# A change to a kernel

A Trainium2 kernel in raw Bass. Each change is traced through the code before it is run; then its result is given, and at the end why.

## The inputs

From the reference program:

~~~python
D_MODEL = 1024
BATCH = 1
SEQ = 512
DEPTH = 2
GRID_W = 64
CTX_LEN = 256
EPS = 1e-6
ROPE_BASE = 10000.0
Q_BLOCK = 128
NEG_INF = -1e30
A_HEADS = 4
A_NOPE = 128
A_ROPE = 64
A_V = 128
A_Q_RANK = 256
A_KV_RANK = 128
B_HEADS = 8
B_KV_HEADS = 2
B_HD = 64
WINDOW = 128
C_HEADS = 4
C_DK = 64
C_DV = 128
C_DECAY_RANK = 16
C_DECAY_TEMP = 16.0
C_CHUNK = 64
D_HEADS = 4
D_KV_HEADS = 2
D_HD = 128
N_BRANCH = 4
BRANCH_W = 512
D_FF = 4 * D_MODEL
A_COLS = A_Q_RANK + A_KV_RANK + A_ROPE
B_COLS = (B_HEADS + 2 * B_KV_HEADS) * B_HD
C_COLS = 2 * C_HEADS * C_DK + 2 * C_HEADS * C_DV + 2 * C_DECAY_RANK
D_COLS = (D_HEADS + 2 * D_KV_HEADS) * D_HD
GATE_COLS = N_BRANCH * D_MODEL
IN_SPLITS = (A_COLS, B_COLS, C_COLS, D_COLS, GATE_COLS)
IN_COLS = A_COLS + B_COLS + C_COLS + D_COLS + GATE_COLS
kernel_name = 'hybrid_parallel_mixer_flow_block'
_drawn_inputs = setup_inputs
def setup_inputs(seed: int = 0) -> dict:
    key = jax.random.key(seed)
    ks = jax.random.split(key, 24)
    f32 = jnp.float32
    L, D = DEPTH, D_MODEL
    def nrm(k, shape, scale):
        return jax.random.normal(k, shape, f32) * scale
    def gain(k, shape):
        return 1.0 + 0.05 * jax.random.normal(k, shape, f32)
    return {
        'x': nrm(ks[0], (BATCH, SEQ, D), 1.0),
        'c': nrm(ks[1], (BATCH, D), 1.0),
        'ctx': nrm(ks[2], (BATCH, CTX_LEN, D), 1.0),
        'c_ctx': nrm(ks[3], (D,), 1.0),
        'ada_w': nrm(ks[4], (L, D, 6 * D), 0.5 * D ** -0.5),
        'ada_b': nrm(ks[5], (L, 6 * D), 0.01),
        'norm1_w': gain(ks[6], (L, D)),
        'norm2_w': gain(ks[7], (L, D)),
        'w_in': nrm(ks[8], (L, D, IN_COLS), D ** -0.5),
        'mla_q_norm_w': gain(ks[9], (L, A_Q_RANK)),
        'mla_w_uq': nrm(ks[10], (L, A_Q_RANK, A_HEADS * (A_NOPE + A_ROPE)), A_Q_RANK ** -0.5),
        'mla_kv_norm_w': gain(ks[11], (L, A_KV_RANK)),
        'mla_w_ukv': nrm(ks[12], (L, A_KV_RANK, A_HEADS * (A_NOPE + A_V)), A_KV_RANK ** -0.5),
        'swa_sink': nrm(ks[13], (L, B_HEADS), 1.0),
        'gla_w_decay': nrm(ks[14], (L, 2, C_DECAY_RANK, C_HEADS * C_DK), C_DECAY_RANK ** -0.5),
        'gla_b_decay': nrm(ks[15], (L, 2, C_HEADS * C_DK), 0.01),
        'gla_norm_w': gain(ks[16], (L, C_DV)),
        'gqa_q_norm_w': gain(ks[17], (L, D_HD)),
        'gqa_k_norm_w': gain(ks[18], (L, D_HD)),
        'w_branch': nrm(ks[19], (L, N_BRANCH, BRANCH_W, D), BRANCH_W ** -0.5),
        'w_o': nrm(ks[20], (L, D, D), D ** -0.5),
        'mlp_w1': nrm(ks[21], (L, D, D_FF), D ** -0.5),
        'mlp_w2': nrm(ks[22], (L, D_FF, D), D_FF ** -0.5),
        'final_norm_w': gain(ks[23], (D,)),
    }
def setup_inputs(seed=0):
    import zlib
    import numpy as np
    out = dict(_drawn_inputs(seed))
    spreads = {}
    factors = {'norm1_w': 3.5,
     'mla_q_norm_w': 8.0,
     'mla_kv_norm_w': 8.0,
     'swa_sink': 64.0,
     'gla_b_decay': 8.0,
     'gla_norm_w': 7.152,
     'gqa_q_norm_w': 8.0,
     'gqa_k_norm_w': 8.0}
    for name, (base, spread) in spreads.items():
        noise = np.random.default_rng([zlib.crc32(name.encode()), seed]).standard_normal(out[name].shape)
        drawn = base * np.exp(spread * noise) if base else spread * noise
        out[name] = __import__('jax').numpy.asarray(drawn.astype(out[name].dtype))
    for name, factor in factors.items():
        out[name] = (out[name] * factor).astype(out[name].dtype)
    return out
~~~

## The kernel

This version passes the check below. Parts that the changes do not touch are left out, as marked.

~~~python
import numpy as np
import concourse.bass as bass
from concourse import mybir
from contextlib import ExitStack, contextmanager
P = 128
D_MODEL, SEQ, CTX, DEPTH, GRID_W = 1024, 512, 256, 2, 64
T = SEQ + CTX
KT = D_MODEL // P
NB, LB = T // P, SEQ // P
EPS, ROPE_BASE, NEG_INF = 1e-6, 10000.0, -1e30
A_HEADS, A_NOPE, A_ROPE, A_V, A_Q_RANK, A_KV_RANK = 4, 128, 64, 128, 256, 128
B_HEADS, B_KV, B_HD, WINDOW = 8, 2, 64, 128
# ... lines 13 to 29 left out
BRANCH_INDEX = {"A": 0, "B": 1, "C": 2, "D": 3}
# ... lines 31 to 36 left out
PROJ = {
    "C": [("r", h) for h in range(4)] + [("misc", 0), ("q", 0), ("q", 1), ("k", 0), ("k", 1)] + [("v", h) for h in range(4)],
# ... lines 39 to 48 left out
LATER_GATES = ({"C": LEVEL_GATES + 5 * WHOLE_GATES[0], "A": 3, "B": 8, "D": 4},
               {"C": LEVEL_GATES + 5 * WHOLE_GATES[1], "A": 2, "B": 5, "D": 3})
# ... lines 51 to 57 left out
    def __init__(self, sem, unit=1, half=False, credit=0):
        self.sem, self.unit, self.half, self.credit = sem, unit, half, credit
# ... lines 60 to 64 left out
    def next(self, sig, n=1):
        if self.turn is None:
            self.taken[sig] = self.taken.get(sig, 0) + n
            return self.taken[sig] * sig.unit + sig.credit
        self.body[sig] = self.body.get(sig, 0) + n
        first = (self.taken.get(sig, 0) + self.body[sig]) * sig.unit + sig.credit
        return self.turn * (self.per_turn(sig) * sig.unit) + first
# ... lines 72 to 94 left out
    def next(self, slot, sig):
        free = self.last(slot)
        self.declared[sig] = self.declared.get(sig, 0) + 1
        self.held[slot] = (sig.sem, self.declared[sig] + sig.credit)
        return free
    def job_before_last(self, counts, x, sig):
        before = self.declared.get(sig, 0) + sig.credit - 1 + x
# ... lines 102 to 106 left out
def build(nc, w_ada, w8, w_gate, w_merge, xT, cvec, cols_d, small_d, wdec_d, tabs_d, const_d, glamask_d, winmask_d, out):
# ... lines 108 to 110 left out
    with ctx:
# ... lines 112 to 210 left out
        job_done = sig("job_done")
# ... lines 212 to 215 left out
        ff_read = sig("ff_read", credit=2)
# ... lines 217 to 219 left out
        x_saved, out_saved = sig("x_saved", unit=16), sig("out_saved", unit=16)
# ... lines 221 to 228 left out
        copied, r_read, tr_done = sig("copied"), sig("r_read"), sig("tr_done")
# ... lines 230 to 249 left out
        def col(layer, name, k=0):
# ... lines 251 to 275 left out
        def outputs(branch, layer):
            return C_HEADS if branch == "C" else sum(t["last"] for t in attention_tiles(branch, layer))
# ... lines 278 to 286 left out
        def later_steps(branch, layer, hooks):
            n = LEVEL_GATES if branch == "C" else LATER_GATES[layer][branch]
# ... lines 289 to 304 left out
        EARLY = next(n for n, (kind, j) in enumerate(PROJ["C"]) if kind == "v")
        EARLY_COPIES = sum(kind != "r" for kind, _ in PROJ["C"][:EARLY])
# ... lines 307 to 314 left out
        QS = rows("QS", R_X, B_HEADS, f32r)
        KS = [rows(f"KS{k}", R_S + k, 1, f32r) for k in range(3)] + [rows("KS3", R_S + 12, 1, f32r)]
        K_HIGH, K_LOW = [KS[0][:, 0, :], KS[1][:, 0, :]], [KS[2][:, 0, :], KS[3][:, 0, :]]
        QT = [SS[:, 3 + k, :] for k in range(3)]
        KD = at("KD", [2, T], f32, (R_X + 4) * ROW)
        VT = {"C": [XS[:, 4, :], XS[:, 5, :]], "B": [SS[:, 6, :], SS[:, 6, :]], "D": [XS[:, 6, :], XS[:, 7, :]]}
# ... lines 321 to 354 left out
        def proj_slot_at(branch, n, p):
            return 1 if branch == "C" and n == 2 else 2 * p
# ... lines 357 to 475 left out
        def _(pool):
# ... lines 477 to 485 left out
            def tables(b, layer):
                if b == "C":
# ... lines 488 to 496 left out
            for layer in range(DEPTH):
# ... lines 498 to 501 left out
                else:
                    pool.wait_ge(ff_read.sem, w.next(ff_read, 2 * FF_GROUPS * KT))
                    pool.dma_start(x_kept, X[:, :, :]).then_inc(x_saved.sem, 16)
                    pool.wait_ge(x_saved.sem, w.next(x_saved))
                tables("C", layer)
# ... lines 507 to 513 left out
                for b, after in zip(BRANCHES, BRANCHES[1:] + "M"):
                    if b == "C":
                        pool.wait_ge(copied.sem, w.next(copied, COPIES["C"] + (OTHER_COPIES if layer else 0)))
# ... lines 517 to 528 left out
                    if after != "M":
                        pool.wait_ge(gate_ready.sem, w.next(gate_ready, {"C": 2, "A": KT - 2 - SMALL_PIECES + GATES_FIRST}.get(b, KT)))
# ... lines 531 to 545 left out
        def _(pe):
# ... lines 547 to 737 left out
            def project(branch, nq):
                plan = PROJ[branch]
                for n in range(len(plan) + 1):
                    if n < len(plan):
                        kind = plan[n][0]
                        narrow = kind in ("r", "q", "cq")
                        if branch == "C" and n == 0:
# ... lines 745 to 751 left out
                        elif branch != "C" or n != 1:
# ... lines 753 to 758 left out
                    if branch == "C" and n == EARLY:
# ... lines 760 to 762 left out
                    kind, j = plan[n - 1]
# ... lines 764 to 766 left out
                    if kind == "v":
                        pe.wait_ge(copied.sem, slots.declared[copied] - (n < len(plan)))
# ... lines 769 to 778 left out
                    if branch == "D" and n >= 2 and plan[n - 2][0] in "qk":
                        pe.wait_ge(normed.sem, w.next(normed))
                        rotate(1 + 2 * (n % 2), rotated(branch, *plan[n - 2]))
            def branch_c(layer, nq):
                nc_q = nq // P
                pe.wait_ge(copied.sem, w.next(copied, COPIES["C"] - EARLY_COPIES))
                chain_begins()
                steps = later_steps("C", layer, C_HEADS * (len(LEVELS) + 1))
# ... lines 787 to 985 left out
            def merge(branch, layer, nq, groups):
                held = {"C": 1, "B": nq // P}.get(branch, 2 if nq == T else 1)
# ... lines 988 to 1011 left out
                    for x in range(KT):
                        hidden(x, loop)
                    for x in range(KT):
                        back(x, loop)
                group("first")
                p = jobs[0] % 2
                with w.loop(FF_GROUPS - 2, 2 * KT):
                    group("loop")
                jobs[0] += (FF_GROUPS - 3) * 2 * KT
                slots.after_loop(ff_read, (FF_GROUPS - 2) * 2 * KT, (2 * p, 2 * (1 - p)))
                group("last")
            pe.wait_ge(consts_in.sem, w.next(consts_in, 3))
            pe.wait_ge(init_done.sem, w.next(init_done))
            pe.wait_ge(cs_ready.sem, w.next(cs_ready))
            for layer in range(DEPTH):
                nq = queries(layer)
                if layer == 0:
                    first_modulation(0)
                    norm_sum(T)
                    first_columns(0)
                    for c in range(1, FIRST_PIECES - 1):
                        first_modulation(c)
                        first_columns(c)
                for b in BRANCHES:
                    if b in "BD":
                        pe.wait_ge(tab_in.sem, w.next(tab_in))
                    project(b, nq)
                    if b == "C":
                        branch_c(layer, nq)
                    if b == "A":
                        branch_a(nq)
                    if b == "B":
                        pe.wait_ge(split_low.sem, w.next(split_low, B_SPLITS))
                        pe.wait_ge(masks_split.sem, w.next(masks_split))
                    if b in "BD":
                        pe.wait_ge(copied.sem, w.next(copied, COPIES[b] - (b == "B")))
                        pe.wait_ge(roped.sem, w.next(roped, sum(kind != "v" for kind, _ in PROJ[b])))
                    if b != "C":
                        attention(b, layer)
                    merge(b, layer, nq, outputs(b, layer))
                for k in range(KT - 1):
                    job(Mh, Ml, nq, x_updated, per_k=m_low if k == 0 else None)
                last_job(Mh, Ml, nq, x_updated)
                mlp(nq)
        @block.scalar
        def _(act):
            w = Counts(act)
            jobs = [0]
            kept = [0]
            def done(ins):
                ins.then_inc(act_own.sem, 1)
                act.wait_ge(act_own.sem, w.next(act_own))
            def high(n, layer=None):
                p, layer = n % 2, jobs[0] // N_JOBS if layer is None else layer
                act.wait_ge(raw_full[p].sem, w.next(raw_full[p]))
                size, to = SIZES[layer][n], wh[home(layer * N_JOBS + n)]
                act.activation(to[:, 0:size, :], raw[p][:, 0:size, :], ACT.Copy).then_inc(high_done.sem, 1)
            def square(k, n, lo=0):
                if (k == 2 or k >= 4) and lo == 0:
                    act.wait_ge(part_summed.sem, w.next(part_summed))
# ... lines 1072 to 1078 stand in the diff
                    between()
                if square_before is not None:
                    act.wait_ge(x_updated.sem, w.next(x_updated))
                    square(*square_before)
                act.wait_ge(job_done.sem, w.next(job_done))
                jobs[0] += 1
                return n % 2
            def rsqrt(src, n, dim, rstd, sums_to_take=1):
                act.wait_ge(sum_done.sem, w.next(sum_done, sums_to_take))
                act.activation(rstd[:, 0:n], src[:, 0:n], ACT.Ln, scale=1.0 / dim, bias=epsc[:, 0:1]).then_inc(ln_read.sem, 1)
                act.wait_ge(ln_read.sem, w.next(ln_read))
                act.activation(rstd[:, 0:n], rstd[:, 0:n], ACT.Exp, scale=-0.5).then_inc(rstd_ready.sem, 1)
            def later_begins():
                n = jobs[0] % N_JOBS
                high(n + 1)
            def later_out(layer, part):
                if part == last_part(layer):
                    act.wait_ge(job_done.sem, w.next(job_done))
                    jobs[0] += 1
                else:
                    act.wait_ge(part_done.sem, w.next(part_done))
                if part == 0 and kept[0] > 0:
                    act.wait_ge(logits_saved.sem, 16 * kept[0])
                dst, src = (logits_out[:, 0:SEQ], later[:, 0:SEQ]) if part == 0 else (logits_out[:, SEQ:T], later[:, 0:CTX])
                act.activation(dst, src, ACT.Copy).then_inc(logits_copied.sem, 1)
                if part == last_part(layer):
                    kept[0] += 1
            def whole_latents_out(layer, i):
                if layer:
                    act.wait_ge(job_done.sem, w.next(job_done))
                    jobs[0] += 1
                else:
                    act.wait_ge(part_done.sem, w.next(part_done))
                if kept[0] > 0:
                    act.wait_ge(logits_saved.sem, 16 * kept[0])
                act.activation(logits_out[:, 0:SEQ], level_at[i], ACT.Copy).then_inc(logits_copied.sem, 1)
            def whole_over(layer, more):
                if layer == 0:
                    act.wait_ge(job_done.sem, w.next(job_done))
                    jobs[0] += 1
                    act.activation(logits_out[:, SEQ:T], beside[:, 0:CTX], ACT.Copy).then_inc(logits_copied.sem, 1)
                kept[0] += 1
                later_high(more)
            def later_high(more):
                if more:
                    n = (jobs[0] + 1) % N_JOBS
                    high(n)
            def first_norm(n, gain, shift_at):
                act.wait_ge(part_summed.sem, w.next(part_summed))
                rsqrt(slot[1], n, D_MODEL, tmp[:, 2, :])
                high(0)
                high(1)
                for k in range(KT):
                    if k == KT - 2:
                        high(2)
                    if k % 2 == 0:
                        act.wait_ge(gain_ready.sem, w.next(gain_ready))
                    act.wait_ge(scaled.sem, w.next(scaled))
                    for lo, hi, side in sides(n):
                        done(act.activation(tmp[:, k % 2, lo:hi], tmp[:, k % 2, lo:hi], ACT.Identity,
                                            scale=gain[:, k, side:side + 1], bias=mod[:, shift_at + k, side:side + 1]))
                    act.activation(Hh[:, k, 0:n], tmp[:, k % 2, 0:n], ACT.Copy).then_inc(h_high.sem, 1)
            def norm(n, shift_at, updated, wave=False):
# ... lines 1142 to 1171 left out
                for i, piece in enumerate(pieces[:KT] if wave else pieces):
                    if i == (6 if wave else 2):
                        rstd_of(1)
                    if piece[0] == KT - 2 and piece[1] == 0:
                        high(n_job + 2)
# ... lines 1177 to 1180 left out
                    for piece in pieces[KT:]:
                        high_part(piece)
                return context_parts
            def decays(layer, h):
                act.wait_ge(z_done.sem, w.next(z_done))
                done(act.activation(diff[0][:, 0:T], decay_slot(h)[:, 0:T], ACT.Abs, bias=col(layer, "c_bias", h)))
                done(act.activation(diff[0][:, 0:T], diff[0][:, 0:T], ACT.Exp, scale=-1.0))
                act.activation(diff[0][:, 0:T], diff[0][:, 0:T], ACT.Ln, bias=1.0).then_inc(abs_ready.sem, 1)
            def project(branch, layer, nq, context_parts=None):
                plan = PROJ[branch]
                def copy_out(n, kind, j, s):
                    nn = nq if kind in ("r", "q", "cq") else T
                    if kind == "r":
                        act.activation(QY[:, j, 0:nn], s[:, 0:nn], ACT.Sigmoid).then_inc(sil_ready.sem, 1)
                    elif kind == "misc":
                        act.activation(misc, s[:, 0:T], ACT.Copy).then_inc(copied.sem, 1)
                    elif branch == "C" and kind in "qk":
                        dst, scale = (qq, C_DK ** -0.5) if kind == "q" else (kk, 1.0)
                        for half in range(2):
                            for copy in range(2):
                                ins = act.activation(dst[copy * C_DK:(copy + 1) * C_DK, 2 * j + half, 0:nn],
                                                     s[half * C_DK:(half + 1) * C_DK, 0:nn], ACT.Copy, scale=scale)
                        ins.then_inc(copied.sem, 1)
                    elif kind == "v":
                        act.activation(VT[branch][j % 2], s[:, 0:T], ACT.Copy).then_inc(copied.sem, 1)
                    elif branch == "A":
                        act.activation(SQ["A"][n % 2][:, 0:nn], s[:, 0:nn], ACT.Square).then_inc(squared.sem, 1)
                        act.activation(XS[:, j if kind == "cq" else 2, 0:nn], s[:, 0:nn], ACT.Copy).then_inc(copied.sem, 1)
                    elif branch == "B":
                        if n >= 3:
                            act.wait_ge(split_low.sem, w.next(split_low))
                        act.activation(rotated("B", kind, j)[:, 0:nn], s[:, 0:nn], ACT.Copy).then_inc(copied.sem, 1)
                    else:
                        act.activation(SQ["D"][n % 2][:, 0:nn], s[:, 0:nn], ACT.Square).then_inc(squared.sem, 1)
                        act.activation(QY[:, j, 0:nn] if kind == "q" else KD[:, j, 0:nn], s[:, 0:nn], ACT.Copy).then_inc(copied.sem, 1)
                def splits_into_high(n):
                    split_into_high(*plan[n - 2])
                    if n == len(plan) - 1:
                        split_into_high(*plan[n - 1])
                def split_into_high(kind, j):
                    act.wait_ge(roped.sem, w.next(roped))
                    src = rotated("B", kind, j)
                    for g in range(B_KV):
                        part = slice(g * B_HD, (g + 1) * B_HD)
                        if kind == "q":
                            ins = act.activation(QS[part, 2 * j + g, 0:nq], src[part, 0:nq], ACT.Copy)
                        else:
                            for copy in range(2):
                                ins = act.activation(K_HIGH[g][copy * B_HD:(copy + 1) * B_HD, 0:T], src[part, 0:T], ACT.Copy)
                    ins.then_inc(split_high.sem, 1)
                    if (kind, j) == PROJ["B"][-2]:
                        if layer == 0:
                            act.wait_ge(masks_in.sem, w.next(masks_in, 2))
                        act.activation(ident_r[:, :], ident, ACT.Copy)
                        act.activation(winmask_r[:, :, :], winmask[:, :, :], ACT.Copy).then_inc(masks_split.sem, 1)
                if branch == "C":
                    act.preload_act_table(ACT.Sigmoid)
                for n in range(len(plan) + 1):
                    if n < len(plan):
                        if plan[n][0] == "misc":
# ... lines 1241 to 1248 stand in the diff
                    if n == 0:
                        continue
                    kind, j = plan[n - 1]
                    beside = 1 + 2 * ((n - 1) % 2)
                    if branch == "B":
                        continue
                    if kind == "v":
                        act.wait_ge(tr_done.sem, w.next(tr_done))
                        act.activation(V[:, j, :], slot[beside][:, 0:T], ACT.Copy).then_inc(copied.sem, 1)
                    elif branch == "A" and kind == "ckv":
                        rsqrt(slot[3], T, A_KV_RANK, RSTD["A"][1], 1)
                    elif branch == "D":
                        if n > 2:
                            act.wait_ge(normed.sem, w.next(normed))
                        rsqrt(slot[beside], nq if kind == "q" else T, D_HD, RSTD["D"][(n - 1) % 2])
                if branch == "B":
                    act.wait_ge(split_low.sem, w.next(split_low, B_SPLITS - 2))
                if branch == "A":
                    rsqrt(slot[1], nq, A_Q_RANK, RSTD["A"][0], 2)
                if branch == "D":
                    act.wait_ge(normed.sem, w.next(normed, 2))
            def branch_c(layer, nq):
                f, b = slice(0, C_DK), slice(C_DK, P)
                hooks = len(LEVELS) + 1
                ends = later_ends("C", layer, C_HEADS * hooks)
                def gates_out(h, n):
                    for j, part in ends[h * hooks + n]:
                        later_out(layer, part)
                        later_high(part == last_part(layer))
                later_begins()
                def output_squares():
                    act.wait_ge(oc_done.sem, w.next(oc_done))
                    act.activation(acc[:, 0:nq], slot[1][:, 0:nq], ACT.Square).then_inc(squared.sem, 1)
                def output_high(h):
                    act.wait_ge(y_full.sem, w.next(y_full))
                    act.activation(Yh[:, h, 0:nq], QY[:, h, 0:nq], ACT.Copy).then_inc(y_high.sem, 1)
                def levels_over():
                    act.wait_ge(q_ready.sem, w.next(q_ready, 2))
                    act.wait_ge(k_ready.sem, w.next(k_ready, 2))
                for h in range(C_HEADS):
                    if h > 0:
                        levels_over()
                    act.wait_ge(diff_ready.sem, w.next(diff_ready))
                    act.activation(ee[0][f, 0:T], cumy[f, 0:T], ACT.Exp, scale=1.0 / C_TEMP)
                    act.activation(ee[0][b, 0:T], diff[0][b, 0:T], ACT.Exp, scale=1.0 / C_TEMP)
                    act.activation(ee[1][f, 0:T], diff[0][f, 0:T], ACT.Exp, scale=1.0 / C_TEMP)
                    act.activation(ee[1][b, 0:T], cumy[b, 0:T], ACT.Exp, scale=1.0 / C_TEMP)
                    act.activation(dec[:, :], tot[:, :], ACT.Exp, scale=1.0 / C_TEMP).then_inc(inter_e.sem, 1)
                    if h > 0:
                        output_squares()
                    whole_latents_out(layer, 0)
                    if h > 0:
                        act.wait_ge(lvl_done.sem, w.next(lvl_done, len(LEVELS)))
                    for n, m in enumerate(LEVELS):
                        if n == 0:
                            act.wait_ge(inter_qk.sem, w.next(inter_qk))
                        if n >= 2:
                            act.wait_ge(q_ready.sem, w.next(q_ready))
                            act.wait_ge(k_ready.sem, w.next(k_ready))
                            gates_out(h, n - 2)
                        act.wait_ge(diff_ready.sem, w.next(diff_ready))
# ... lines 1310 to 1412 left out
            def merge(branch, nq):
                act.preload_act_table(ACT.Sigmoid)
                for x in range(KT):
                    n = jobs[0] % N_JOBS
                    p = n % 2
                    high(n + 1)
# ... lines 1419 to 1441 left out
                    row = ada_prod[t % 2][:, side, :]
                    ins = act.activation(row, row, ACT.Copy, accum_out=mod[:, ADA_FIRST + t, side:side + 1])
                ins.then_inc(ada_summed.sem, 1)
            def ada_sum(t, loop):
                act.wait_ge(ada_read.sem, w.next(ada_read))
                for side in range(ada_sides(loop)):
                    row = ada_prod[t % 2][:, side, :]
                    ins = act.activation(row, row, ACT.Copy, accum_out=mod_some[:, t, side:side + 1])
                ins.then_inc(ada_summed.sem, 1)
            def mlp(nq, layer):
                ada = layer < DEPTH - 1
                def group(n, loop):
                    first, final = loop == "first", loop == "last"
                    def hidden_high(p, j):
                        act.wait_ge(ff_read.sem, w.next(ff_read))
                        act.activation(Uh[:, j, 0:nq], tmp[:, 2 + p, 0:nq], ACT.Copy).then_inc(u_high.sem, 1)
                    for x in range(2 * KT):
                        p = (n + x) % 2
                        over = final and x == 2 * KT - 1
                        if not (first and x < 2) and not over:
                            high(n + x + 1 if first else n + 2 * KT + x + 1)
                        if over and ada:
                            high(0, layer + 1)
                        if 0 < x <= KT:
                            hidden_high(1 - p, x - 1)
                        if final and x > KT:
                            act.wait_ge(ff_read.sem, w.next(ff_read))
                            square(x - KT - 1, nq)
                        if ada:
                            for t in ada_tiles(loop, x):
                                ada_sum(t, loop)
                        if over:
                            if ada:
                                high(1, layer + 1)
                            return
                        act.wait_ge(job_done.sem, w.next(job_done))
                        if x < KT:
                            act.activation(in_banks(tmp[:, p, 0:nq], first, x, nq), hidden_out(p, first, x, nq), ACT.Relu).then_inc(relu_ready.sem, 1)
                        if first:
                            first_layer_sum(layer, n + x)
                    act.wait_ge(ff_read.sem, w.next(ff_read, KT))
                n = jobs[0] % N_JOBS
                group(n, "first")
                with w.loop(FF_GROUPS - 2, 2 * KT, {ada_read: ADA_PER_LOOP}):
                    group(n, "loop")
                group(n, "last")
                jobs[0] += 2 * KT * FF_GROUPS
            act.preload_act_table_set(EXP_AND_LN)
            act.wait_ge(consts_in.sem, w.next(consts_in, 3))
            act.wait_ge(init_done.sem, w.next(init_done))
            act.activation(cs[:, :], cv[:, :], ACT.Exp, scale=-1.0).then_inc(silu_e.sem, 1)
            for layer in range(DEPTH):
                nq = queries(layer)
                if layer == 0:
                    for k in range(KT):
                        if k % (KT // 2) == 0:
                            half = x_first[k // (KT // 2)]
                            act.wait_ge(half.sem, w.next(half))
                        square(k, T)
                    first_norm(T, gain1, MOD_SHIFT1)
# ... lines 1502 to 1508 stand in the diff
                        branch_c(layer, nq)
                    if b == "A":
                        branch_a(layer, nq)
                    if b != "C":
                        attention(b, layer)
                    merge(b, nq)
                for k in range(KT - 1):
                    begin_job((k - 1, nq) if k else None)
                n = jobs[0] % N_JOBS
                high(n + 1)
                act.wait_ge(x_updated.sem, w.next(x_updated))
                square(KT - 2, nq)
                high(n + 2)
                jobs[0] += 1
                norm(nq, MOD_SHIFT2, x_updated)
                mlp(nq, layer)
            norm(SEQ, None, ff_read)
        @block.vector
        def _(dve):
            w = Counts(dve)
            jobs = [0]
            def done(ins):
                ins.then_inc(dve_own.sem, 1)
                dve.wait_ge(dve_own.sem, w.next(dve_own))
            def low(n, layer=None):
                p, layer = n % 2, jobs[0] // N_JOBS if layer is None else layer
                dve.wait_ge(high_done.sem, w.next(high_done))
                size, to = SIZES[layer][n], home(layer * N_JOBS + n)
                dve.tensor_tensor(wl[to][:, 0:size, :], raw[p][:, 0:size, :], wh[to][:, 0:size, :].bitcast(f32),
                                  ALU.subtract).then_inc(low_done.sem, 1)
            def later_begins():
                n = jobs[0] % N_JOBS
                low(n + 1)
            def later_out(layer, part):
                if part != last_part(layer):
                    return
                dve.wait_ge(job_done.sem, w.next(job_done))
                jobs[0] += 1
            def later_low(more):
                if more:
                    low((jobs[0] + 1) % N_JOBS)
            def add_squares(k, n):
                dve.wait_ge(x_squared.sem, w.next(x_squared))
                if 0 < k < KT - 1:
                    before = tmp[:, 0, 0:n] if k == 1 else tmp[:, 3, 0:n]
                    dve.tensor_tensor(tmp[:, 3, 0:n], before, tmp[:, k % 2, 0:n], ALU.add).then_inc(part_summed.sem, 1)
                    dve.wait_ge(part_summed.sem, w.next(part_summed))
# ... lines 1556 to 1562 stand in the diff
                if squares_before is not None:
                    add_squares(*squares_before)
                dve.wait_ge(job_done.sem, w.next(job_done))
                jobs[0] += 1
                return n % 2
            def low_part(k, n):
                dve.wait_ge(h_high.sem, w.next(h_high))
                dve.tensor_tensor(Hl[:, k, 0:n], tmp[:, k % 2, 0:n], Hh[:, k, 0:n].bitcast(f32), ALU.subtract).then_inc(h_ready.sem, 1)
                dve.wait_ge(h_ready.sem, w.next(h_ready))
            def norm(n, gain, shift_at, second_half, wave=False):
                pieces = norm_pieces(n, wave)
                base = w.taken.get(h_ready, 0)
                halves_in = [0]
                def rstd_wait(hi):
                    need = 1 if hi <= halves(n)[0][1] else 2
                    if need > halves_in[0]:
                        dve.wait_ge(rstd_ready.sem, w.next(rstd_ready, need - halves_in[0]))
                        halves_in[0] = need
                def scale(i):
                    k, lo, hi, side = pieces[i]
                    rstd_wait(hi)
                    before = [j for j in range(i) if pieces[j][0] == k - 3 and pieces[j][2] > lo and pieces[j][1] < hi]
                    if before:
                        dve.wait_ge(h_ready.sem, base + before[-1] + 1)
                    dve.scalar_tensor_tensor(out=norm_row(k)[:, lo:hi], in0=X[:, k, lo:hi], scalar=gain[:, k, side:side + 1],
                                             in1=tmp[:, 2, lo:hi], op0=ALU.mult, op1=ALU.mult).then_inc(scaled.sem, 1)
                def residue(i):
                    k, lo, hi, side = pieces[i]
                    dve.wait_ge(h_high.sem, w.next(h_high))
                    dve.scalar_tensor_tensor(out=Hl[:, k, lo:hi], in0=norm_row(k)[:, lo:hi], scalar=mod[:, shift_at + k, side:side + 1],
                                             in1=Hh[:, k, lo:hi].bitcast(f32), op0=ALU.add, op1=ALU.subtract).then_inc(h_ready.sem, 1)
                    if (k, hi) == (KT - 1, SEQ if wave else n):
                        low(jobs[0] % N_JOBS + 2)
                        if wave:
                            done(dve.tensor_copy(mod[:, ADA_FIRST:ADA_TILES, :], mod_next[:, ADA_FIRST:ADA_TILES, :]))
                dve.wait_ge(gain_ready.sem, w.next(gain_ready))
                w.next(h_ready, len(pieces))
                scale(0)
                if wave:
                    scale(1)
                    second_half()
                    residue(0)
                else:
                    second_half()
                    residue(0)
                    scale(1)
                now = KT if wave else len(pieces)
                for i in range(2, now):
                    scale(i)
                    residue(i - 1)
                residue(now - 1)
                def context_parts():
                    scale(now)
                    for i in range(now + 1, len(pieces)):
                        scale(i)
                        residue(i - 1)
                    residue(len(pieces) - 1)
                return context_parts
            def last_norm(n, layer, second_half):
                for i, (lo, hi, _) in enumerate(halves(n)):
# ... lines 1623 to 1634 left out
            def first_half(where, gate_at, n, then=None):
                dve.wait_ge(half_done.sem, w.next(half_done))
                last_half(KT - 1, where, gate_at, n, 0).then_inc(x_half.sem, 1)
                if then is not None:
                    low(*then)
# ... lines 1640 to 1643 left out
            def first_norm(layer):
# ... lines 1645 to 1665 left out
                    dve.wait_ge(half.sem, w.next(half))
                piece_in(0)
                dve.wait_ge(rstd_ready.sem, w.next(rstd_ready))
                scale(0)
                piece_in(1)
                piece_columns(0)
                scale(1)
                piece_columns(1)
                low(0)
                piece_in(2)
                low(1)
                scale(2)
                piece_columns(2)
                scale(3)
                scale(4)
                scale(5)
                piece_in(3)
                scale(6)
                piece_columns(3)
                scale(7)
                low(2)
                low_part(KT - 2, T)
                low_part(KT - 1, T)
                w.next(gain_ready, FIRST_PIECES)
            def rope(row, rotated_at, t, parts=P, src=None):
                src = row if src is None else src
                dve.wait_ge(rot_done.sem, w.next(rot_done))
                r = slice(0, parts)
                dve.tensor_tensor(t[r, 0:SEQ], rotated_at[r, 0:SEQ], sin_t[r, :], ALU.mult).then_inc(rot_read.sem, 1)
                done(dve.tensor_tensor(row[r, 0:SEQ], src[r, 0:SEQ], cos_t[r, :], ALU.mult))
                dve.wait_ge(rot_read.sem, w.next(rot_read))
                dve.tensor_tensor(row[r, 0:SEQ], row[r, 0:SEQ], t[r, 0:SEQ], ALU.add).then_inc(roped.sem, 1)
            def decay_sums(layer, h, within=None):
                f, b = slice(0, C_DK), slice(C_DK, P)
                dve.wait_ge(abs_ready.sem, w.next(abs_ready))
                dve.tensor_scalar(la, decay_slot(h)[:, 0:T], col(layer, "c_bias", h), 0.0, ALU.add, ALU.min).then_inc(la_read.sem, 1)
                dve.wait_ge(la_read.sem, w.next(la_read))
                done(dve.tensor_tensor(la, la, diff[0], ALU.subtract))
                cx = cumx.rearrange("p (b s) -> p b s", s=P)
                lc = la.rearrange("p (b s) -> p b s", s=P)
                dve.memset(cx[:, :, 0:1], 0.0)
                for c in range(NB):
                    ins = dve.tensor_tensor_scan(cx[:, c, 1:P], ones[:, 0:P - 1], lc[:, c, 0:P - 1], 0.0, ALU.mult, ALU.add)
                done(ins)
                if within is not None:
                    within()
                dve.tensor_tensor(cumy[f, :], cumx[f, :], la[f, :], ALU.add)
                dve.tensor_copy(cumy[b, :], cumx[b, :])
                done(dve.tensor_tensor(tot[:, :].unsqueeze(2), cx[:, :, P - 1:P], lc[:, :, P - 1:P], ALU.add))
                totb = tot[:, :].unsqueeze(2).to_broadcast([P, NB, P])
                dve.tensor_tensor(diff[0].rearrange("p (b s) -> p b s", s=P), totb, cumy.rearrange("p (b s) -> p b s", s=P),
                                  ALU.subtract).then_inc(diff_ready.sem, 1)
            def project(branch, layer, nq, context_parts=None):
                plan = PROJ[branch]
                for n in range(len(plan) + 1):
                    if n < len(plan):
                        split_before = branch == "B" and n > 0
                        p = begin_job(between=(lambda: rope_and_split(nq, n - 1)) if split_before else None)
                        kind, j = plan[n]
                        if kind == "r":
# ... lines 1726 to 1731 stand in the diff
                    if n > 0 and branch == "D" and plan[n - 1][0] in "qk":
                        kind, j = plan[n - 1]
                        nn = nq if kind == "q" else T
                        row = QY[:, j, 0:nn] if kind == "q" else KD[:, j, 0:nn]
                        dve.wait_ge(rstd_ready.sem, w.next(rstd_ready))
                        dve.scalar_tensor_tensor(out=row, in0=row, scalar=col(layer, "d_" + kind), in1=RSTD["D"][(n - 1) % 2][:, 0:nn],
                                                 op0=ALU.mult, op1=ALU.mult).then_inc(normed.sem, 1)
                    if branch == "D" and n >= 2 and plan[n - 2][0] in "qk":
                        rope(rotated(branch, *plan[n - 2]), slot[1 + 2 * (n % 2)], ROT[branch])
                        dve.wait_ge(roped.sem, w.next(roped))
            def rope_and_split(nq, n):
                if n > 0:
                    split_into_low(nq, *PROJ["B"][n - 1])
                rope(rotated("B", *PROJ["B"][n]), slot[1 + 2 * (n % 2)], ROT["B"])
                dve.wait_ge(roped.sem, w.next(roped))
                if n == len(PROJ["B"]) - 2:
                    split_into_low(nq, *PROJ["B"][n])
            def split_into_low(nq, kind, j):
                dve.wait_ge(split_high.sem, w.next(split_high))
                src = rotated("B", kind, j)
                for g in range(B_KV):
                    part, other = slice(g * B_HD, (g + 1) * B_HD), slice((1 - g) * B_HD, (2 - g) * B_HD)
                    if kind == "q":
                        high = QS[part, 2 * j + g, 0:nq].bitcast(f32)
                        ins = dve.tensor_tensor(QS[other, 2 * j + g, 0:nq], src[part, 0:nq], high, ALU.subtract)
                    else:
                        high = K_HIGH[g][part, 0:T].bitcast(f32)
                        for copy in range(2):
                            ins = dve.tensor_tensor(K_LOW[g][copy * B_HD:(copy + 1) * B_HD, 0:T], src[part, 0:T], high, ALU.subtract)
                ins.then_inc(split_low.sem, 1)
            def branch_c(layer, nq):
                f, b = slice(0, C_DK), slice(C_DK, P)
                dve.wait_ge(copied.sem, w.next(copied, COPIES["C"] + (OTHER_COPIES if layer else 0)))
                dve.wait_ge(r_read.sem, w.next(r_read, 4))
                hooks = len(LEVELS) + 1
                ends = later_ends("C", layer, C_HEADS * hooks)
                later_begins()
                def gates_out(h, n):
                    for j, part in ends[h * hooks + n]:
                        later_out(layer, part)
                def gates_low(h, n):
                    if n < 0:
                        h, n = h - 1, n + hooks
                    if h >= 0:
                        for j, part in ends[h * hooks + n]:
                            later_low(part == last_part(layer))
                def whole_out(more=True):
                    later_out(layer, last_part(layer))
                    later_low(more)
                def gated_output(h):
                    dve.wait_ge(squared.sem, w.next(squared, 1 + (OTHER_SQUARES if layer and h == 0 else 0)))
                    dve.scalar_tensor_tensor(out=QY[:, h, 0:nq], in0=slot[1][:, 0:nq], scalar=col(layer, "c_norm"), in1=QY[:, h, 0:nq],
                                             op0=ALU.mult, op1=ALU.mult).then_inc(oc_read.sem, 1)
                def normed_output(h):
                    dve.wait_ge(oc_read.sem, w.next(oc_read))
                    dve.wait_ge(rstd_ready.sem, w.next(rstd_ready))
                    dve.tensor_tensor(QY[:, h, 0:nq], QY[:, h, 0:nq], acc[:, 0:nq], ALU.mult).then_inc(y_full.sem, 1)
                def output_low(h):
                    dve.wait_ge(y_full.sem, w.next(y_full))
                    dve.wait_ge(y_high.sem, w.next(y_high))
# ... lines 1792 to 1883 left out
            def branch_a(layer, nq):
# ... lines 1885 to 1902 left out
                for j in range(2):
                    dve.wait_ge(a_high.sem, w.next(a_high))
                    for odd in range(2):
                        part, other = slice(odd * A_ROPE, (odd + 1) * A_ROPE), slice((1 - odd) * A_ROPE, (2 - odd) * A_ROPE)
                        high = Yh[part, 2 * j + odd, 0:nq].bitcast(f32)
                        ins = dve.tensor_tensor(Yh[other, 2 * j + odd, 0:nq], QR[part, j, 0:nq], high, ALU.subtract)
# ... lines 1909 to 1974 left out
            def merge(branch, layer, nq):
                for x in range(KT):
                    n = jobs[0] % N_JOBS
                    p = n % 2
                    low(n + 1)
# ... lines 1980 to 2001 left out
            def mlp(nq, layer):
                n = jobs[0] % N_JOBS
                ada = layer < DEPTH - 1
                def group(first_tile, loop):
# ... lines 2006 to 2011 left out
                    for x in range(2 * KT):
                        p = (n + x) % 2
                        over = final and x == 2 * KT - 1
                        if not (first and x < 2) and not over:
                            low(n + x + 1 if first else n + 2 * KT + x + 1)
                        if over and ada:
                            low(0, layer + 1)
# ... lines 2019 to 2077 left out
            for layer in range(DEPTH):
# ... lines 2079 to 2093 left out
                for b in BRANCHES:
# ... lines 2095 to 2097 left out
                    if b == "C":
# ... lines 2099 to 2103 left out
                    if b != "C":
# ... lines 2105 to 2116 left out
                low(n + 1)
# ... lines 2118 to 2218 left out
~~~

## The check

Each version is built for the chip and then run in the instruction-level simulator with its race detector on. The run must end, and the outputs must be finite and agree with the reference within bounds. A version can fail by a data race, a semaphore race, a deadlock, NaN or inf, wrong values, a read of memory that it has not written, or a refusal by the build. The simulator fills memory that was never written with NaN and refuses most reads of bytes that still belong to an earlier tile.

## Change 1, to the kernel above

~~~diff
--- before.py
+++ after.py
@@ -1072,7 +1072,7 @@
                 act.activation(tmp[:, k % 2, lo:n], X[:, k, lo:n], ACT.Square).then_inc(x_squared.sem, 1)
             def begin_job(square_before=None, between=None):
                 layer, n = divmod(jobs[0], N_JOBS)
-                if n > 1:
+                if n > 1 and not (layer and n == 2):
                     high(n + 1)
                 first_layer_sum(layer, n)
                 if between is not None:
@@ -1241,8 +1241,11 @@
                             act.preload_act_table_set(EXP_AND_LN)
                         split_before = branch == "B" and n > 1
                         p = begin_job(between=(lambda: splits_into_high(n)) if split_before else None)
+                        if branch == "C" and layer and n == EARLY:
+                            act.wait_ge(x_saved.sem, w.next(x_saved))
                         copy_out(n, plan[n][0], plan[n][1], slot[proj_slot_at(branch, n, p)])
                         if branch == "C" and n == 1 and context_parts is not None:
+                            high(3)
                             context_parts()
                     if branch == "C" and n == EARLY:
                         decays(layer, 0)
@@ -1502,7 +1505,6 @@
                     context_parts = None
                 else:
                     context_parts = norm(T, MOD_SHIFT1, ff_read, True)
-                    act.wait_ge(x_saved.sem, w.next(x_saved))
                 for b in BRANCHES:
                     project(b, layer, nq, context_parts)
                     if b == "C":
@@ -1556,7 +1558,7 @@
             def begin_job(squares_before=None, between=None):
                 layer, n = divmod(jobs[0], N_JOBS)
                 first_layer_product(layer, n)
-                if n > 1 and n != EARLY + 1:
+                if n > 1 and n != EARLY + 1 and not (layer and n == 2):
                     low(n + 1)
                 if between is not None:
                     between()
@@ -1726,6 +1728,7 @@
                             dve.wait_ge(sil_ready.sem, w.next(sil_ready))
                             dve.tensor_tensor(QY[:, j, 0:nq], slot[proj_slot_at(branch, n, p)][:, 0:nq], QY[:, j, 0:nq], ALU.mult).then_inc(r_read.sem, 1)
                         if branch == "C" and n == 1 and context_parts is not None:
+                            low(3)
                             context_parts()
                     if branch == "C" and n == EARLY:
                         decay_sums(layer, 0, lambda: low(EARLY + 2))
~~~

### Trace

1. Hunks in order.
   - ACT `begin_job`: `high(3)` is skipped at n = 2 of layer 1.
   - ACT `project`: the `x_saved` wait is added before the copy at n = EARLY of layer 1, and `high(3)` after the copy at n = 1, before `context_parts()` (`raw[1]`, `wh`, `high_done`).
   - ACT layer loop: the `x_saved` wait after `norm` is removed.
   - DVE `begin_job`: `low(3)` is skipped at n = 2 of layer 1.
   - DVE `project`: `low(3)` is added at n = 1, before `context_parts()` (`wl`, `low_done`).

2. Is `high(3)` still issued exactly once per layer? Layer 0 has `context_parts = None`, so the new line is dead there and n = 2 still calls `high(3)`. Layer 1 has it non-None; n = 1 of branch C calls it and n = 2 does not. Later projects have job numbers above 2. Layer 1 runs high 0 and 1 in the MLP's last group, 2 in `norm`, then 3, then 4 at n = 3: the same sequence. DVE's guards mirror this, its `n != EARLY + 1` exception still standing.

3. Does `high(3)` choose the right layer and buffer? After `begin_job` for n = 1, `jobs[0]` is N_JOBS + 2, so `jobs[0] // N_JOBS` is 1, provided N_JOBS exceeds 2, which it must. Then p = 1, and `home(N_JOBS + 3)` is unchanged from the earlier call, which also ran with `jobs[0]` = N_JOBS + 2. The DVE computes the same values.

4. Could `high(3)` overwrite weights that PE still reads? `home` is not printed. Before, the call stood after n = 1's `act.wait_ge(job_done.sem, w.next(job_done))` and before n = 2's wait. The new place is also between those two waits. Jobs 0 and 1 are therefore known finished in both cases, whether the homes number two or three. The DVE has the same pair of `job_done` waits around `low(3)`.

5. Can the new order lock up? ACT needs `raw_full[1]` for job 3; `raw[1]` was last used by `high(1)` and `low(1)`, both from before the norm. The DVE's `low(3)` waits `high_done`, which ACT raises before entering its `context_parts`. ACT's context copies then wait for `scaled`, which the DVE raises after `low(3)`. ACT does not wait for `low(3)` by name. No cycle closes: raw load, high, low, scale, high part, residue.

6. Can PE now run ahead onto unfinished context columns? Job 3 may start before the context parts end. In layer 1 it is an "r" job, narrow by `narrow = kind in ("r", "q", "cq")`. ACT copies `s[:, 0:nn]` with nn = nq; the last norm and x output use SEQ, which fits nq = 512 in layer 1. Job 4, "misc", spans T. Its weights come from `low(4)` at n = 3, which the DVE issues after the last context `residue`, and ACT's `high(4)` likewise follows the context copies. PE's h waits at lines 745 to 758 are left out, but their place is untouched.

7. PSUM reuse: job 3 goes to `2 * p` = slot 2, last held by job 1. The slot allocator's release on `r_read` is unchanged, and the DVE issues job 1's multiply before `low(3)`. Job 2 stays in slot 1. No new bank pairing follows from the move.

8. What did the removed `x_saved` wait protect? Pool does `pool.dma_start(x_kept, X[:, :, :])`, which reads X; a write over X first would race. EARLY is 9: four r, misc, two q, two k, then v. The copy at n = 9 writes `VT["C"][0]`, `XS[:, 4, :]`, and by the neighbouring `R_X` layouts XS lies over X. The new wait stands before it. The decay writes at EARLY, and the DVE's sums behind `abs_ready`, follow the wait too.

9. ACT's writes at n = 0 to 8 now run unguarded: QY, `misc`, `qq`, `kk`, the H context parts, and the weight splits into `wh`. QY rows 0 and 1 are written before `context_parts` reads all of `X[:, k, lo:hi]`, so QY rows 0 and 1 do not lie on X. The homes of `misc`, `qq` and `kk` are in lines left out; no printed line puts them on X.

10. Wait value: `w.next(x_saved)` is still taken once on ACT, in layer 1, outside any `w.loop`, giving 16. Pool raises it without depending on ACT's first nine copies, since `ff_read` is from the MLP.

11. Weighing: no fault appears in the moved weight splits. The riskiest access is an early copy over X during the save; for the first seen writer, `XS[:, 4, :]`, the new wait at EARLY closes it. The layout of `qq`, `kk` and `misc` remains the residual doubt. The forecast is a pass.

Verdict before the run: it passes the check (chance of passing: 77 in 100).

### Result

The version passed the check.

## Why change 1 passed

A near version failed with a data race:

~~~text
RaceCondition: Single-core race (core 0)
WRITE(XS_60) without proper synchronization with prior op READ(X_49) that updates x_saved to 16, but this WRITE only waited on x_saved >= 0. The prior op is SDMA packets on SWDGE queue 0 (qPoolDynamic) engines 0,1,2,3,4,5,6,7,8,9,10,11,12,13,14,15 (#67 on engine 0).
Prior Instruction I-1374 :  PL DMACopy wait:S[ff_read]>=66 out=[dt.float32@x_kept_set:[[6144, 128], [1, 6144]]] in=[dt.float32@X_49_set:[[6144, 128], [1, 6144]]] queue=qPoolDynamic mode=Copy oob_is_err=True cce_op=AluOpType.bypass single_packet=False ant_dge_precooked=False  update:S[x_saved]+=16
[cut]
~~~

From that version to this one:

~~~diff
--- before.py
+++ after.py
@@ -1242,10 +1242,10 @@
                         split_before = branch == "B" and n > 1
                         p = begin_job(between=(lambda: splits_into_high(n)) if split_before else None)
+                        if branch == "C" and layer and n == EARLY:
+                            act.wait_ge(x_saved.sem, w.next(x_saved))
                         copy_out(n, plan[n][0], plan[n][1], slot[proj_slot_at(branch, n, p)])
                         if branch == "C" and n == 1 and context_parts is not None:
                             high(3)
                             context_parts()
-                        if branch == "C" and layer and (plan[n][0], plan[n][1]) == ("v", 0):
-                            act.wait_ge(x_saved.sem, w.next(x_saved))
                     if branch == "C" and n == EARLY:
                         decays(layer, 0)
~~~

The change could most easily have broken at the first write over X while Pool is still saving X with `pool.dma_start(x_kept, X[:, :, :])`. The wait used to stand after `norm`, ahead of the whole layer 1 projection. It now stands at `n == EARLY`, before `copy_out`. PROJ["C"] puts four r, one misc, two q and two k ahead of the first v, so EARLY is 9, and that copy writes `VT["C"][0]`, which is `XS[:, 4, :]`. ACT waits for x_saved to reach 16 in front of it. The rule, from the Trainium skill's DMA page, is that only the full 16 of a DMA's semaphore shows that the transfer is done.

The near version had the same wait after `copy_out`. Its message names a WRITE(XS_60) against the READ(X_49) of that Pool copy, with the write having waited only for `x_saved >= 0`. The printed part omits the writing instruction; it is likely the v copy of head 0, since the only differing lines move the wait across that copy. The pass agrees that nothing in the nine earlier pieces races with the save. The moved `high(3)` and `low(3)` stay one call each in layer 1, between the same two `job_done` waits.

On a chip. No chip run of this version is shown, and a pass in the simulator leaves that open.

The trace in hindsight. The forecast was right. Step 8 decided it: the v copy at n = 9 is the first seen writer over X, and the wait stands in front of it. Its claim "XS lies over X" was a guess from neighbouring layouts, since XS's definition is left out; the message confirms the overlap. Step 9's inference about QY is weak: `context_parts` reads context columns, while the r copies write columns 0:nq, so those reads do not show that QY avoids X. The pass, not that argument, settles QY, `misc`, `qq` and `kk` for the simulator. Step 4 leans on the unseen `home`, step 5 on the unseen loader of `raw`, step 6 on PE's left-out h waits. The counts 9, 16 and slot 2 hold on recount.

To carry over. When a wait on a DMA that saves a buffer is moved later, find the first write over that buffer's bytes on every engine and check that the wait for the full 16 stands before that write, not just after it in the same loop trip.
